# A change to a kernel

A Trainium2 kernel in Tile. Each change is traced through the code before it is run; then its result is given, and at the end why.

## The inputs

From the reference program:

~~~python
D_MODEL = 1024
BATCH = 1
SEQ = 512
DEPTH = 1
MEM_LEN = 256
FOX_HEADS = 8
FOX_HEAD_DIM = 64
DSA_HEADS = 8
DSA_HEAD_DIM = 64
IDX_HEADS = 8
IDX_DIM = 64
MEM_HEADS = 4
MEM_HEAD_DIM = 128
BRANCH_WIDTH = 512
N_BRANCHES = 3
D_FF = 2816
ROPE_THETA = 10000.0
Q_BLOCK = 128
TOPK_MAX = 256
EPS = 1e-6
SPLIT_SIZES = (
    BRANCH_WIDTH, BRANCH_WIDTH, BRANCH_WIDTH,
    FOX_HEADS,
    BRANCH_WIDTH, DSA_HEAD_DIM, DSA_HEAD_DIM,
    IDX_HEADS * IDX_DIM, IDX_DIM, IDX_HEADS,
    BRANCH_WIDTH,
    N_BRANCHES * D_MODEL,
)
SPLIT_POINTS = tuple(int(v) for v in np.cumsum(SPLIT_SIZES)[:-1])
D_IN = int(sum(SPLIT_SIZES))
D_MIX = D_MODEL
C_CONV = D_MIX // 2
C_POOL = D_MIX - C_CONV
CONV_HEADS = 8
CONV_WIDTH = 31
POOL_WINDOWS = (2, 4, 8, 16)
N_POOL_GROUPS = len(POOL_WINDOWS)
POOL_GROUP = C_POOL // N_POOL_GROUPS
D_IN_2 = 2 * C_CONV + C_POOL
D_FF_2 = ((8 * D_MODEL // 3 + 255) // 256) * 256
RMS_EPS = 1e-6
LN_EPS = 1e-5
_drawn_inputs = setup_inputs
def setup_inputs(seed=0):
    out = dict(first_inputs(seed))
    for name, value in second_inputs(seed + 1).items():
        if name != "x":
            out[name + "_2"] = value
    return out
def setup_inputs(seed=0):
    import zlib
    import numpy as np
    out = dict(_drawn_inputs(seed))
    spreads = {}
    factors = {'ffn1_norm': 4.72,
     'mix_norm': 4.511,
     'mem_norm': 8.0,
     'fox_q_norm': 8.0,
     'fox_k_norm': 8.0,
     'dsa_q_norm': 8.0,
     'dsa_k_norm': 8.0,
     'mem_q_norm': 8.0,
     'mem_k_norm': 8.0,
     'ffn2_norm': 6.614,
     'b_in_2': 38.186,
     'b_dw_2': 20.163,
     'ln_g_2': 84.683,
     'ln_b_2': 200.0,
     'g_mix_2': 8.0,
     's_pool_2': 8.0,
     'g_ffn_2': 8.0}
    for name, (base, spread) in spreads.items():
        noise = np.random.default_rng([zlib.crc32(name.encode()), seed]).standard_normal(out[name].shape)
        drawn = base * np.exp(spread * noise) if base else spread * noise
        out[name] = __import__('jax').numpy.asarray(drawn.astype(out[name].dtype))
    for name, factor in factors.items():
        out[name] = (out[name] * factor).astype(out[name].dtype)
    return out
~~~

## The kernel

This version passes the check below. Parts that the changes do not touch are left out, as marked.

~~~python
import heapq
from contextlib import ExitStack
import numpy as np
import concourse.bass as bass
import concourse.tile as tile
from concourse import mybir
from concourse._compat import with_exitstack
F32 = mybir.dt.float32
F32R = mybir.dt.float32r
BF = mybir.dt.bfloat16
I32 = mybir.dt.int32
AF = mybir.ActivationFunctionType
ALU = mybir.AluOpType
AX = mybir.AxisListType
P = 128
S = 512
NT = S // P
D = 1024
KB = D // P
FF = 2816
MEM = 256
EPS = 1e-6
LN_EPS = 1e-5
NEG = -1e30
FILL = -3.0e38
TAKEN = -3.3e38
KSEL = 128
CW = 31
RAW = 2
N_PE = 8
N_POOL = 5
DEPTH = 4
ORDER2 = (0, 5, 1, 4, 2, 3)
YB = 3
T2 = 2
RATIO = 1.05
CHUNKS = (8, 8, 6)
O_FQ, O_FK, O_FV, O_FF, O_DQ, O_DK, O_IQ, O_IK, O_MQ, O_G = (
    0, 512, 1024, 1536, 1544, 2056, 2184, 2696, 2768, 3280)
class Later:
    def __init__(self):
        self.now = 0.0
        self.queue = []
        self.n = 0
    def __call__(self, delay, fn, *a):
        self.n += 1
        heapq.heappush(self.queue, (self.now + delay, self.n, fn, a))
    def advance(self, c):
        end = self.now + (c or 0)
        while self.queue and self.queue[0][0] <= end:
            t, _, fn, a = heapq.heappop(self.queue)
            self.now = max(self.now, t)
            fn(*a)
        self.now = end
    def every(self, period, g):
        def go():
            if next(g, self) is not self:
                self(period, go)
        self(0, go)
    def settle(self):
        while self.queue:
            _, _, fn, a = heapq.heappop(self.queue)
            fn(*a)
later = Later()
class Parts:
    def __init__(self, tiles):
        self.tiles = tiles
    def __getitem__(self, ix):
        n = self.tiles[0].shape[1]
        return self.tiles[ix[1] // n][:, ix[1] % n]
def drain(g):
    for c in g:
        later.advance(c)
def ahead(g, time):
    while time > 0:
        c = next(g)
        later.advance(c)
        time -= c
def weave(main, fill, ratio):
    owed = 0.0
    for c in main:
        later.advance(c)
        owed += ratio * c
        while owed > 0 and fill is not None:
            t = next(fill, None)
            if t is None:
# ... lines 87 to 90 left out
            owed -= t
            later.advance(t)
    if fill is not None:
        drain(fill)
def chain(*gs):
    for g in gs:
        yield from g
@with_exitstack
def block_pair(ctx: ExitStack, tc: tile.TileContext, I, out, dbg=None):
    nc = tc.nc
    dbg = dbg or {}
    later.__init__()
    consts = ctx.enter_context(tc.tile_pool(name="consts", bufs=1))
    wpool = ctx.enter_context(tc.tile_pool(name="wpool", bufs=3))
    small = ctx.enter_context(tc.tile_pool(name="small", bufs=2))
    psum = ctx.enter_context(tc.tile_pool(name="psum", bufs=1, space=bass.MemoryType.PSUM))
    ctx.enter_context(tc.manual_schedule())
    W = {n: (I[n][0] if len(I[n].shape) > 1 else I[n]) for n in I}
    def bank(i, dtype=F32):
        return psum.tile([P, 512], dtype, name=f"bk{i}", tag=f"b{i}", bufs=1)
    def mm(o, l, r, start, stop):
        nc.tensor.matmul(o, l, r, start=start, stop=stop, skip_group_check=True)
    def act(o, i, f=AF.Copy, **k):
        nc.scalar.activation(o, i, f, **k)
    def tt(o, a, b, op, eng=None):
        (eng or nc.vector).tensor_tensor(out=o, in0=a, in1=b, op=op)
    def stt(o, a, s, b, op0, op1):
        nc.vector.scalar_tensor_tensor(o, a, s, b, op0=op0, op1=op1)
    def f(x):
        return x.bitcast(F32)
    plan = []
    def plan_cols(w, r0, nk, pieces, n):
        for s in range(0, nk, n):
            plan.append([(w, r0 + (s * P), min(n, nk - s), c0, cn) for c0, cn in pieces])
    def plan_T(w, r0, nk, c0, cols, n=4):
        for c in range(c0, c0 + cols, 256):
            plan_cols(w, r0, nk, [(c, 256)], n)
    for c in range(4):
        plan_T(W["w_mem_kv"], 0, KB, c * 256, 256)
    def plan_ffn(g, u, d, final=False):
        b0 = 0
        for n in CHUNKS:
            for j in range(b0, b0 + n, 2):
                plan_T(g, 0, KB, j * P, 256)
                plan_T(u, 0, KB, j * P, 256)
            if final and n == CHUNKS[-1]:
                plan_T(d, b0 * P, n - 2, 0, D)
                for c in (0, 512):
# ... lines 139 to 151 left out
    def plan_branch(b, c):
        plan_T(wi, 0, KB, O_G + b * D + c, 512)
        plan_T(W["w_branch"][b], 0, 4, c, 512)
# ... lines 155 to 162 left out
    plan_ffn(W["ffn2_w_gate"], W["ffn2_w_up"], W["ffn2_w_down"])
    for j in ORDER2:
        if j < 4:
            plan_cols(W["w_in_2"], 0, KB, [(512 + P * j, P), (P * j, P)], 4)
# ... lines 167 to 171 left out
    raws, parts = {}, {}
    lo_eng = [None]
    st = {"dma": 0, "prep": 0, "use": 0}
    def w_dma(i):
        t = wpool.tile([P, 4, 256], F32, name="raw", tag="raw", bufs=RAW)
        c = 0
        nk = plan[i][0][2]
        if plan[i][0][4] == 512:
            t = t.rearrange("p (a b) c -> p a (b c)", b=2)
        for w, r0, nk, c0, cn in plan[i]:
            nc.sync.dma_start(t[:, :nk, c:c + cn],
                              w[r0:r0 + nk * P, c0:c0 + cn].rearrange("(k p) c -> p k c", p=P))
            c += cn
        raws[i] = (t, nk, c)
    def w_prep(i):
        t, nk, c = raws.pop(i)
        hi = wpool.tile([P, 4, 256], F32R, name="whi", tag="whi", bufs=3)
        lo = wpool.tile([P, 4, 256], F32R, name="wlo", tag="wlo", bufs=3)
        if c == 512:
            hi = hi.rearrange("p (a b) c -> p a (b c)", b=2)
            lo = lo.rearrange("p (a b) c -> p a (b c)", b=2)
        act(hi[:, :nk, :c], t[:, :nk, :c])
        tt(lo[:, :nk, :c], t[:, :nk, :c], f(hi)[:, :nk, :c], ALU.subtract, lo_eng[0])
        parts[i] = (hi, lo)
    def w_ahead(n):
        while st["prep"] < min(st["use"] + n, len(plan)):
            if st["dma"] <= st["prep"]:
                w_dma(st["dma"])
                st["dma"] += 1
            w_prep(st["prep"])
            st["prep"] += 1
            while st["dma"] < min(st["prep"] + RAW, len(plan)):
                w_dma(st["dma"])
                st["dma"] += 1
    def w_next():
        w_ahead(3)
        r = parts.pop(st["use"])
        st["use"] += 1
        return r
    io = consts.tile([P, P], I32, name="io")
    nc.gpsimd.iota(io, pattern=[[1, P]], base=0, channel_multiplier=-1)
    ident = consts.tile([P, P], F32, name="ident")
    nc.vector.tensor_scalar(ident, io, 0.0, None, op0=ALU.is_equal)
    mhalf = consts.tile([P, 32], F32, name="mhalf")
    nc.gpsimd.memset(mhalf, -0.5)
    ones = consts.tile([P, P], F32, name="ones")
    nc.vector.memset(ones, 1.0)
    h = consts.tile([P, KB, S], F32, name="h")
    aH = consts.tile([P, KB, S], F32R, name="aH")
    aL = consts.tile([P, KB, S], F32R, name="aL")
    acc = consts.tile([P, S], F32, name="acc")
    R = consts.tile([P, S], F32, name="R")
    rt = consts.tile([P, NT], F32, name="rt")
    def rstd(o, s, n, eps, k):
        ms = small.tile([P, 32], F32, name="ms")
        nc.vector.tensor_scalar(ms[:, :k], s, 1.0 / n, eps, op0=ALU.mult, op1=ALU.add)
        nc.gpsimd.tensor_tensor(out=o, in0=ms[:, :k], in1=mhalf[:, :k], op=ALU.pow)
    kvx = tc.tile_pool(name="kv", bufs=1, side="right")
    kvp = kvx.__enter__()
    kmT = kvp.tile([P, 4, MEM], F32, name="kmT")
    vm = kvp.tile([P, 2, 512], F32, name="vm")
    pre = tc.tile_pool(name="pre", bufs=1)
    pp = pre.__enter__()
    memt = pp.tile([P, 2, D], F32, name="memt")
    xt = pp.tile([P, NT, D], F32, name="xt")
    rows0 = pp.tile([16, P], F32, name="rows0")
    rows1 = pp.tile([60, P], F32, name="rows1")
    rows2 = pp.tile([4 * CW, P], F32, name="rows2")
    col_of = {}
    def load_rows(t, names, eng, c):
        r = 0
        for n in names:
            k = W[n].shape[0] // P
            eng.dma_start(t[r:r + k], W[n].rearrange("(k p) -> k p", p=P))
            for i in range(k):
                col_of[n, i] = (c, r + i)
            r += k
    cols0 = consts.tile([P, 16], F32, name="cols0")
    cols = consts.tile([P, 60], F32, name="cols")
    wd = consts.tile([P, 4 * CW], F32, name="wd")
    def col(n, k):
        c, r = col_of[n, k]
        return c[:, r:r + 1]
# ... lines 255 to 262 left out
    load_rows(rows1, ("mix_norm", "ffn2_norm", "g_mix_2", "g_ffn_2", "b_in_2", "b_dw_2",
                      "ln_g_2", "ln_b_2", "s_pool_2"), nc.gpsimd, cols)
    nc.gpsimd.dma_start(rows2, W["w_dw_2"].rearrange("t (c p) -> (t c) p", p=P))
    def bcast_row(n, hd, pool):
        t = pool.tile([P, hd], F32, name=f"bc_{n}")
        nc.gpsimd.dma_start(t, bass.AP(tensor=W[n].tensor, offset=W[n].offset, ap=[[0, P], [1, hd]]))
        return t
    g_fq = bcast_row("fox_q_norm", 64, pp)
# ... lines 271 to 276 left out
    pos = consts.tile([P, NT], I32, name="pos")
    nc.gpsimd.dma_start(pos, I["positions"][0].rearrange("(t p) -> p t", p=P))
    bk = bank(7)
    nc.tensor.transpose(bk[:, :16], rows0, ident[:16, :16])
    nc.vector.tensor_copy(cols0, bk[:, :16])
    mH = pp.tile([P, KB, MEM], F32R, name="mH")
    mL = pp.tile([P, KB, MEM], F32R, name="mL")
# ... lines 284 to 289 left out
    for k in range(KB):
        s = mb[k // 2][:, (k % 2) * MEM:(k % 2 + 1) * MEM]
        act(mH[:, k], s, scale=col("mem_norm", k))
        stt(mL[:, k], s, col("mem_norm", k), f(mH)[:, k], ALU.mult, ALU.subtract)
    msq = pp.tile([P, D], F32, name="msq")
    mss = pp.tile([P, 8], F32, name="mss")
    mrt = consts.tile([P, 2], F32, name="mrt")
    def x_transpose():
        for k in range(KB):
# ... lines 299 to 301 left out
            act(aH[:, k], b, scale=col("ffn1_norm", k))
            stt(aL[:, k], b, col("ffn1_norm", k), f(aH)[:, k], ALU.mult, ALU.subtract)
            nc.vector.tensor_copy(h[:, k], b)
            if k == 3:
# ... lines 306 to 312 left out
    def tok_tile(name, bufs=1):
        return tok_pool[0].tile([P, NT, 256], F32, name=name, tag=name, bufs=bufs)
    def dense_tok(nk, lhs, ntok, ncol, banks, evac):
        nh = nk // 2
        bs = [bank(banks[i % len(banks)]) for i in range(ntok // 2)]
        for s in range(2):
            hi, lo = w_next()
            for t in range(ntok):
                o = bs[t // 2][:, (t % 2) * 256:(t % 2) * 256 + ncol]
                ts = slice(t * P, (t + 1) * P)
                for kk in range(nh):
                    k = s * nh + kk
                    mm(o, lhs[0][:, k, ts], hi[:, kk, :ncol], k == 0 and t % 2 == 0, False)
                    mm(o, lhs[0][:, k, ts], lo[:, kk, :ncol], False, False)
                    mm(o, lhs[1][:, k, ts], hi[:, kk, :ncol], False, k == nk - 1)
                if s and t % 2 == 1 and evac:
                    evac(t // 2, bs[t // 2].rearrange("p (t c) -> p t c", t=2))
                yield nh * 3 * 109
        return bs
    def norm_stages(xs, sqt, y, nt, nh, hd):
        n = nt * nh
        w = slice(0, nh * hd)
        rs = small.tile([P, 32], F32, name="rs")
        def a():
            act(sqt[:, :nt, w], xs[:, :nt, w], AF.Square)
        def b():
            ss = small.tile([P, 32], F32, name="ss")
            nc.vector.tensor_reduce(out=ss[:, :n].rearrange("p (t n) -> p t n", t=nt),
                                    in_=sqt[:, :nt, w].rearrange("p t (n d) -> p t n d", d=hd),
                                    op=ALU.add, axis=AX.X)
            rstd(rs[:, :n], ss[:, :n], hd, EPS, n)
        def c():
            rs3 = rs[:, :n].rearrange("p (t n) -> p t n", t=nt)
            tt(y[:, :nt, w].rearrange("p t (n d) -> p t n d", d=hd),
               xs[:, :nt, w].rearrange("p t (n d) -> p t n d", d=hd),
               rs3[:, :, :, None].to_broadcast([P, nt, nh, hd]), ALU.mult)
        return a, b, c
    def to_T(src, dst, nt, bk_i, eng, gain=None):
        b = bank(bk_i)
        for t in range(nt):
            nc.tensor.transpose(b[:, t * P:(t + 1) * P], src[t] if isinstance(src, list) else src[:, t], ident)
        if eng == "act":
            act(dst, b[:, :nt * P], scale=1.0 if gain is None else gain)
        elif gain is None:
            nc.vector.tensor_copy(dst, b[:, :nt * P])
        else:
            nc.vector.tensor_scalar(dst, b[:, :nt * P], gain, None, op0=ALU.mult)
# ... lines 360 to 362 left out
            def ev(i, b, c=c, xs=xs):
                for t in range(2):
                    dst = xs[:, t] if c < 2 else vm[:, t, (c - 2) * 256:(c - 1) * 256]
                    act(dst, b[:, t], scale=mrt[:, t:t + 1])
# ... lines 367 to 379 left out
                def fin(c=c, y=y):
                    for j in range(2):
                        to_T(y[:, :2, j * P:(j + 1) * P], kmT[:, 2 * c + j], 2, 6 + j, "act")
                later(8000, fin)
    gpair = pp.tile([P, 2, P], F32, name="gpair")
    gcols = consts.tile([P, 2], F32, name="gcols")
    gfx, gmx = gcols[:, 0:1], gcols[:, 1:2]
    def const_cols():
        b = bank(6)
        nc.tensor.transpose(b[:, :60], rows1, ident[:60, :60])
        nc.tensor.transpose(b[:, P:P + 4 * CW], rows2, ident[:4 * CW, :4 * CW])
        nc.vector.tensor_copy(cols, b[:, :60])
        nc.vector.tensor_copy(wd, b[:, P:P + 4 * CW])
    def gain_pairs():
        for e in range(2):
            stt(gpair[:, 0, e * 64:(e + 1) * 64], g_fq, 0.125, g_fk, ALU.mult, ALU.mult)
        stt(gpair[:, 1], g_mq, 128.0 ** -0.5, g_mk, ALU.mult, ALU.mult)
    def gain_cols():
        b = bank(7)
        for e in range(2):
            nc.tensor.transpose(b[:, e * P:(e + 1) * P], gpair[:, e], ident)
            nc.vector.tensor_copy(gcols[:, e:e + 1], b[:, e * P:e * P + 1])
# ... lines 402 to 406 left out
    identr = consts.tile([P, P], F32R, name="identr")
    act(identr, ident)
    identb = consts.tile([P, P], BF, name="identb")
    nc.vector.tensor_copy(identb, ident)
    tri = consts.tile([P, P], F32, name="tri")
    nc.vector.tensor_scalar(tri, io, 0.0, None, op0=ALU.is_ge)
    cmaskb = consts.tile([P, P], BF, name="cmaskb")
# ... lines 414 to 419 left out
    MAGIC = 1.5 * 2.0 ** 23
    cosd = consts.tile([P, NT, 32], F32, name="cosd")
    sind = consts.tile([P, NT, 2, 32], F32, name="sind")
    def rope_tables():
        with tc.tile_pool(name="rt", bufs=1) as rp:
            posf = rp.tile([P, NT], F32, name="posf")
            nc.vector.tensor_copy(posf, pos)
            inv = rp.tile([P, 32], F32, name="inv")
            for i in range(32):
                nc.gpsimd.memset(inv[:, i:i + 1], float(np.float32(10000.0 ** (-(2 * i) / 64))))
            ang = rp.tile([P, NT, 32], F32, name="ang")
            for t in range(NT):
                nc.vector.tensor_scalar(ang[:, t], inv, posf[:, t:t + 1], None, op0=ALU.mult)
            n = rp.tile([P, NT, 32], F32, name="n")
# ... lines 434 to 445 left out
    rope_tables()
    def dense_T(nk, rhs, outs, evac=None):
        n = min(4, nk) if nk != 6 else 3
        for s in range(nk // n):
            hi, lo = w_next()
            last = (s + 1) * n == nk
            groups = [range(n)] if not last or n <= 2 else [range(n - 2), range(n - 2, n)]
            for g in groups:
                for m in range(2):
                    for kk in g:
                        k = s * n + kk
                        cs = slice(m * P, (m + 1) * P)
                        mm(outs[m], hi[:, kk, cs], rhs[0][:, k], k == 0, False)
                        mm(outs[m], hi[:, kk, cs], rhs[1][:, k], False, False)
                        mm(outs[m], lo[:, kk, cs], rhs[0][:, k], False, k == nk - 1)
                        if kk % 2 and kk != g[-1]:
                            yield 2 * 3 * 216
                    if evac and k == nk - 1:
                        evac(m, outs[m])
                    yield (2 - len(g) % 2) * 3 * 216
    def stats_a():
        b = bank(6)
        for t in range(NT):
            mm(b[:, t:t + 1], acc[:, t * P:(t + 1) * P], ones[:, 0:1], True, True)
        rstd(rt, b[:, :NT], D, EPS, NT)
    def bcast_r(b):
        for t in range(NT):
            mm(b[:, t * P:(t + 1) * P], rt[:, t:t + 1].to_broadcast([P, P]), ident, True, True)
    def stats_b():
        b = bank(7)
        bcast_r(b)
        act(R, b)
    def h_add(m, b, scale, gain):
        stt(h[:, m], b, scale, h[:, m], ALU.mult, ALU.add)
        if gain is None:
            return
        act(aH[:, m], h[:, m], scale=col(gain, m))
        if m == 0:
            act(acc, h[:, m], AF.Square)
        else:
            sq = scratch[0]()
            act(sq, h[:, m], AF.Square)
            tt(acc, acc, sq, ALU.add, nc.gpsimd)
        stt(aL[:, m], h[:, m], col(gain, m), f(aH)[:, m], ALU.mult, ALU.subtract)
    bi = [0]
    scratch = [None]
    def next_banks(n=6):
        a = (bi[0] + 1) % n
        bi[0] = (bi[0] + 2) % n
        return a, bi[0]
    def rot(n=6):
        bi[0] = (bi[0] + 1) % n
        return bank(bi[0])
    def ffn(first, scale, gain, down=None, beside=None):
        with tc.tile_pool(name="ffn", bufs=2, reuse_waits="tile") as fp:
            b0 = 0
            scratch[0] = lambda: fp.tile([P, S], F32, name="t", tag="t", bufs=2)
            for ci, n in enumerate(CHUNKS):
                hH = fp.tile([P, 8, S], F32R, name="hH", bufs=1)
                hL = fp.tile([P, 8, S], F32R, name="hL", bufs=1)
                for j in range(0, n, 2):
                    G = [rot(), rot()]
                    drain(dense_T(KB, (aH, aL), G))
                    U = [rot(), rot()]
# ... lines 510 to 516 left out
                    for m in range(2):
                        t = fp.tile([P, S], F32, name="t", tag="t")
                        tt(t, G[m], R, ALU.mult)
                        s = fp.tile([P, S], F32, name="s")
                        act(s, t, AF.Silu)
                        p = fp.tile([P, S], F32, name="p")
# ... lines 523 to 525 left out
                    for m in range(2):
                        t = fp.tile([P, S], F32, name="t", tag="t")
# ... lines 528 to 548 left out
    with tc.tile_pool(name="mix", bufs=1, reuse_waits="tile") as mp:
        tok_pool[0] = mp
        scratch[0] = lambda: mp.tile([P, S], F32, name="sq", tag="p", bufs=4)
        def slot(i, shape, dtype, name):
            return mp.tile(shape, dtype, name=name, tag=f"s{i}")
        four = [P, 4, S]
        xd = mp.tile([P, NT, 208], F32, name="xd")
        dkT = mp.tile([P, S], F32, name="dkT")
        ikT = slot("D", [P, S], F32, "ikT")
        iqT = slot("A", four, F32, "iqT")
        work = [mp.tile([P, (t + 1) * P], F32, name=f"work{t}") for t in range(NT)]
        cosq = mp.tile([P, NT, 2, 32], F32, name="cosq")
        sinq = mp.tile([P, NT, 2, 32], F32, name="sinq")
        cosi = cosd[:, :, None, :].to_broadcast([P, NT, 2, 32])
        def ev_tok(dst):
            def ev(i, b):
                for t in range(2):
                    d = dst(2 * i + t)
                    act(d, b[:, t, :d.shape[-1]], scale=rt[:, 2 * i + t:2 * i + t + 1])
            return ev
        def rope_sin(y, tmp, nh, sn):
            y4 = y[:, :, :nh * 64].rearrange("p t (n e d) -> p t n e d", e=2, d=32)
            t4 = tmp[:, :, :nh * 64].rearrange("p t (n e d) -> p t n e d", e=2, d=32)
            for e in range(2):
                tt(t4[:, :, :, e], y4[:, :, :, 1 - e],
                   sn[:, :, e][:, :, None, :].to_broadcast([P, y.shape[1], nh, 32]), ALU.mult, nc.gpsimd)
        def rope_cos(y, o, nh, cs=None, hs=slice(0, NT)):
            n = y.shape[1]
            if cs is None:
                tt(o[:, :, :nh * 64].rearrange("p t (m d) -> p t m d", d=32),
                   y[:, :, :nh * 64].rearrange("p t (m d) -> p t m d", d=32),
                   cosd[:, hs][:, :, None, :].to_broadcast([P, n, nh * 2, 32]), ALU.mult)
            else:
                tt(o[:, :, :nh * 64].rearrange("p t (n d) -> p t n d", d=64),
                   y[:, :, :nh * 64].rearrange("p t (n d) -> p t n d", d=64),
                   cs.rearrange("p t e d -> p t (e d)")[:, :, None, :].to_broadcast([P, n, nh, 64]), ALU.mult)
        ready = {}
        def want(n, *cs):
            if not all((n, c) in ready for c in cs):
                print("early", n)
                later.settle()
        def proj_tok(name, dstT, c, gain, roped, nh=4, hd=64, norm=True, banks=(0, 1)):
            xs = tok_tile("xs")
            y = {}
            def half(i):
                hs = slice(2 * i, 2 * i + 2)
                x2 = xs[:, hs]
                def y2():
                    if i not in y:
                        y[i] = mp.tile([P, 2, 256], F32, name="y", tag="yh", bufs=YB)
                    return y[i]
                def tmp():
                    return mp.tile([P, 2, 256], F32, name="t2", tag="t2", bufs=T2)
                if norm:
                    fns = []
                    def na():
                        fns.extend(norm_stages(x2, tmp(), y2(), 2, nh, hd))
                        fns[0]()
# ... lines 607 to 615 left out
                    def ra():
                        tm.append(tmp())
                        rope_sin(src(), tm[0], 4, (sinq if q else sind)[:, hs])
                    def rb():
                        rope_cos(src(), y2(), 4, cosq[:, hs] if q else None, hs)
                    def rc():
                        tt(y2(), y2(), tm[0], ALU.add)
# ... lines 623 to 628 left out
            def ev(i, b):
                ev_tok(lambda t: xs[:, t])(i, b)
                dl["d"] = half(i)
            def fin(j=0):
                to_T([y[t // 2][:, t % 2, j * P:(j + 1) * P] for t in range(NT)], dstT[:, 2 * c + j], NT, 5, "act" if j else "dve", gain)
                if j == 0:
                    later(1300, fin, 1)
                else:
                    ready[name, c] = True
            yield from dense_tok(KB, (aH, aL), NT, 256, banks, ev)
            later(dl["d"] + 2000, fin)
        c_t = mp.tile([P, NT, 8], F32, name="c_t")
        iw = mp.tile([P, NT, 8], F32, name="iw")
# ... lines 642 to 645 left out
            def ev():
                for i in range(2):
                    ev_tok(lambda t: xd[:, t])(i, bs[i].rearrange("p (t c) -> p t c", t=2))
# ... lines 649 to 655 left out
        sm8 = lambda n: small.tile([P, NT, 8], F32, name=n, bufs=1)
        lf = sm8("lf")
        def d1():
            d["tm"] = mp.tile([P, NT, 64], F32, name="dsq", tag="p", bufs=4)
# ... lines 660 to 673 left out
        def d2():
            d["y"] = mp.tile([P, NT, P], F32, name="dy", tag="p", bufs=4)
            ss = small.tile([P, 32], F32, name="ss")
            nc.vector.tensor_reduce(out=ss[:, :NT], in_=d["tm"], op=ALU.add, axis=AX.X)
            d["rs"] = small.tile([P, 32], F32, name="rs")
# ... lines 679 to 691 left out
        def d3():
            tt(d["ll"], d["ll"], d["dd"], ALU.add)
            nc.vector.tensor_scalar(lf, d["fz"], 0.0, None, op0=ALU.min)
            tt(lf, lf, d["ll"], ALU.subtract)
            y = d["y"]
            tt(y[:, :, :64], xd[:, :, 0:64], d["rs"][:, :NT, None].to_broadcast([P, NT, 64]), ALU.mult)
            tt(y[:, :, :64], y[:, :, :64], g_dk[:, None, :].to_broadcast([P, NT, 64]), ALU.mult)
            d["z"] = mp.tile([P, NT, P], F32, name="dz", tag="p", bufs=4)
            rope_sin(y, d["z"], 2, sind)
        def d4():
            y = d["y"]
            rope_cos(y, y, 2)
            tt(y, y, d["z"], ALU.add)
            d["zz"] = mp.tile([P, 2, NT, P], F32, name="dzz", tag="PT")
            z2 = y.rearrange("p t (n d) -> p t n d", d=64)
            for e in range(2):
                nc.vector.tensor_copy(d["zz"][:, e].rearrange("p t (r d) -> p t r d", d=64),
                                      z2[:, :, e:e + 1].to_broadcast([P, NT, 2, 64]))
        def d5():
            to_T(d["zz"][:, 0], dkT, NT, 4, "act")
            to_T(d["zz"][:, 1], ikT, NT, 5, "dve")
            b = bank(7)
            for t in range(NT):
                for s in range(t + 1):
                    mm(b[:, t * 8:(t + 1) * 8], tri if s == t else ones, lf[:, s], s == 0, s == t)
            nc.vector.tensor_copy(c_t, b[:, :32].rearrange("p (t n) -> p t n", t=NT))
# ... lines 718 to 720 left out
        V = slot("B", [P, NT, 512], F32, "V")
        mqT = slot("C", four, F32, "mqT")
        def fox_v():
            for c in range(2):
                yield from dense_tok(KB, (aH, aL), NT, 256, (0, 1),
                                     ev_tok(lambda t: V[:, t, c * 256:(c + 1) * 256]))
        def mem_q():
            for c in range(2):
                yield from proj_tok("mq", mqT, c, gmx, None, nh=2, hd=128)
        def idx_units():
            for t in range(NT):
                n = (t + 1) * P
                for hd in range(8):
# ... lines 734 to 736 left out
                    rl = mp.tile([P, S], F32, name="rl", tag="p", bufs=4)
# ... lines 738 to 747 left out
        def topk():
            for i in range(KSEL // 8):
                m8 = [small.tile([P, 8], F32, name=f"m8{t}") for t in range(NT)]
# ... lines 751 to 766 left out
        def attention(*kinds):
            units = [(kind[1:], hd, t) for kind in kinds for hd in kind[0] for t in range(NT)]
            live = {}
            PT = {}
            def s0(i):
# ... lines 772 to 775 left out
                nm = small.tile([P, 1], F32, name="nm", bufs=4)
# ... lines 777 to 779 left out
                else:
                    pt = mp.tile([P, S], F32, name="pe", tag="p", bufs=4)
# ... lines 782 to 784 left out
            def s1(i):
                (nkeys, _, mx, _), hd, t = units[i]
                n = nkeys(t)
                b, nm = live[i]
                l = small.tile([P, 1], F32, name="l", bufs=4)
                pt = b if mx else mp.tile([P, S], F32, name="pe", tag="p", bufs=4)
                act(pt[:, :n], b[:, :n], AF.Exp, bias=nm, scale=-1.0 if mx else 1.0, accum_out=l)
                live[i] = (pt, l)
            def s2(i):
                pt, l = live[i]
                n = units[i][0][0](units[i][2])
                rl = small.tile([P, 1], F32, name="rl1", bufs=4)
                nc.vector.reciprocal(rl, l)
                nc.vector.tensor_scalar(pt[:, :n], pt[:, :n], rl, None, op0=ALU.mult)
            def s3(i):
                (nkeys, *_), hd, t = units[i]
                pt, l = live[i]
                nk = nkeys(t) // P
                b = bank(4)
                for k in range(nk):
                    nc.tensor.transpose(b[:, k * P:(k + 1) * P], pt[:, k * P:(k + 1) * P], ident)
                live[i] = b
            def s4(i):
                (nkeys, *_), hd, t = units[i]
                nk = nkeys(t) // P
                b = live.pop(i)
                if hd not in PT:
                    PT[hd] = mp.tile([P, NT, S], F32, name="PT", tag="PT")
                act(PT[hd][:, :nk, t * P:(t + 1) * P], b[:, :nk * P].rearrange("p (k q) -> p k q", k=nk))
            N = len(units)
# ... lines 815 to 830 left out
        def split_out(pair, b, oH, oL):
            act(oH[:, pair], b)
            tt(oL[:, pair], b, f(oH)[:, pair], ALU.subtract)
        obank = {}
        def causal_pv(val, fin):
            def pv(hd, PT):
                pair, s = divmod(hd, 2)
                if s == 0:
                    obank[pair] = bank(6 + pair % 2)
                b = obank[pair]
                for k in range(NT):
                    mm(b[s * 64:(s + 1) * 64, k * P:], val(hd, k), PT[:, k, k * P:], k == 0, k == NT - 1)
                if s == 1:
                    fin(pair, b)
            return pv
# ... lines 846 to 849 left out
        def fox_qk():
            for c in range(2):
                yield from proj_tok("fq", fqT, c, gfx, None)
                yield from proj_tok("fk", fkT, c, None, None)
        def mem_qk_mm(hd, t, o):
            mm(o, mqT[:, hd, t * P:(t + 1) * P], kmT[:, hd], True, True)
        def mem_pv(hd, PT):
            b = bank(6 + hd % 2)
            for k in range(2):
                mm(b, vm[:, k, hd * P:(hd + 1) * P], PT[:, k], k == 0, k == 1)
            split_out(hd, b, ocH, ocL)
# ... lines 861 to 869 left out
        def two_banks():
            if fill_banks[0]:
                return [bank(i) for i in fill_banks[0]]
            return [rot(4), rot(4)]
        def gate_cols(z):
            for c in range(2):
                def ev(m, b):
                    tt(z[:, 2 * c + m], b, R, ALU.mult)
                    act(z[:, 2 * c + m], z[:, 2 * c + m], AF.Tanh, scale=0.5)
                yield from dense_T(KB, (aH, aL), two_banks(), ev)
        def branch_cols(z, half, first, oH, oL, done=None):
            for c in range(2):
                def ev(m, b):
                    j = 2 * c + m
                    if first:
                        stt(merged[half][:, j], z[:, j], 1.0, b, ALU.add, ALU.mult)
                    else:
                        stt(z[:, j], z[:, j], 1.0, b, ALU.add, ALU.mult)
                        tt(merged[half][:, j], merged[half][:, j], z[:, j], ALU.add, nc.gpsimd)
                        if done:
                            later(2500, done, half, j)
                yield from dense_T(4, (oH, oL), two_banks(), ev)
        def branch_c():
            for half in range(2):
                z = slot("I", four, F32, "zc")
                yield from gate_cols(z)
                yield from branch_cols(z, half, True, ocH, ocL)
        kvx2 = tc.tile_pool(name="kv2", bufs=1, side="right", reuse_waits="tile")
        kp2 = kvx2.__enter__()
        aq = kp2.tile([P, 2, 2, S], F32R, name="aq")
        def fox_aug():
            tar = mp.tile([P, NT, 2, 2, P], F32R, name="tar", tag="PT")
            flat = tar.rearrange("p a b c d -> p (a b c d)")
            z = mp.tile([P, S], F32, name="zero", tag="p", bufs=4)
# ... lines 904 to 909 left out
            nl = small.tile([P, NT, 8], F32, name="nl")
            nc.vector.tensor_scalar(nl, c_t, -1.0, None, op0=ALU.mult)
            n4 = nl.rearrange("p t (s n) -> p t s n", s=2)
            for s in range(2):
                for q, src in ((0, c4), (1, n4)):
                    o = 0 if q == 0 else 2
                    act(v[:, :, q, s, :, o], src[:, :, s])
                    tt(v[:, :, q, s, :, o + 1], src[:, :, s], f(v[:, :, q, s, :, o]), ALU.subtract)
                    for e in range(2):
                        act(v[:, :, q, s, :, 2 - o + e], one[:, :, s])
            def fin():
                for q in range(2):
                    for s in range(2):
                        b = bank(6 + s, F32R)
                        for t in range(NT):
                            nc.tensor.transpose(b[:, t * P:(t + 1) * P], tar[:, t, q, s], identr)
                        act(aq[:, q, s], f(b))
                ready["aq", 0] = True
# ... lines 928 to 933 left out
        def fox_qk_mm(hd, t, o):
            r0 = (hd % 2) * 64
            n = (t + 1) * P
            qs = slice(t * P, n)
            a0 = 32 * (hd % 4)
            mm(o, fqT[r0:r0 + 64, hd // 2, qs], fkT[r0:r0 + 64, hd // 2, :n], True, False)
            mm(o, aq[a0:a0 + 4, 0, hd // 4, qs], aq[a0:a0 + 4, 1, hd // 4, :n], False, False)
            mm(o[:, t * P:], identb, cmaskb, False, True)
# ... lines 942 to 944 left out
        def dsa_q():
            for c in range(2):
                yield from proj_tok("dq", dqT, c, None, "q")
# ... lines 948 to 953 left out
        def fox_out(pair, b):
            act(oaF[:, pair], b)
            if pair == 3:
                oa.append(slot("B", four, F32R, "oaH"))
                oa.append(slot("F", four, F32R, "oaL"))
                for j in range(4):
                    act(oa[0][:, j], oaF[:, j])
                    tt(oa[1][:, j], oaF[:, j], f(oa[0])[:, j], ALU.subtract)
        def branch_a():
            yield from dsa_q()
            yield from gate_cols(za)
            while not oa:
                yield 0
            yield from branch_cols(za, 0, False, *oa)
            z = slot("E", four, F32, "za2")
            yield from gate_cols(z)
            yield from branch_cols(z, 1, False, *oa)
        def dsa_qk_mm(hd, t, o):
            r0 = (hd % 2) * 64
            n = (t + 1) * P
            if hd == 0 and t == 0:
                want("dq", 0, 1)
                drain(background)
            mm(o, dqT[r0:r0 + 64, hd // 2, t * P:n], dkT[r0:r0 + 64, :n], True, True)
        ob = []
        def dsa_out(pair, b):
            if pair == 0:
                ob.append(slot("G", four, F32R, "obH"))
                ob.append(slot("D", four, F32R, "obL"))
            split_out(pair, b, *ob)
# ... lines 984 to 992 left out
        def mg_split(half, j):
            if j == 0:
                mgH[half] = slot("BI"[half], four, F32R, f"mgH{half}")
                mgL[half] = slot("FH"[half], four, F32R, f"mgL{half}") if half == 0 else slot("E", four, F32R, "mgL1")
            act(mgH[half][:, j], merged[half][:, j])
            tt(mgL[half][:, j], merged[half][:, j], f(mgH[half])[:, j], ALU.subtract)
        for half in range(2):
            z = slot("E", four, F32, "zb") if half == 0 else mp.tile(four, F32, name="zb1", tag="PT")
# ... lines 1001 to 1008 left out
    T_PE, T_POOL = list(range(N_PE)), list(range(N_PE, N_PE + N_POOL))
    T_DVE = list(range(N_PE + N_POOL, CW))
    dgx = tc.tile_pool(name="dg", bufs=1, side="right", reuse_waits="tile")
    dgp = dgx.__enter__()
    dgH = dgp.tile([P, N_PE, 4, P], F32R, name="dgH")
    dgL = dgp.tile([P, N_PE, 4, P], F32R, name="dgL")
    wdh = dgp.tile([P, 4 * CW], F32R, name="wdh")
    act(wdh, wd)
    wdl = dgp.tile([P, 4 * CW], F32, name="wdl")
    tt(wdl, wd, f(wdh), ALU.subtract)
    def diagonals():
        n = 0
        for tap in T_PE:
            for j in range(4):
                c = tap * 4 + j
                act(dgH[:, tap, j], ident, scale=f(wdh)[:, c:c + 1])
                act(dgL[:, tap, j], ident, scale=wdl[:, c:c + 1])
                n += 1
                if n % 4 == 0:
                    yield
        yield
# ... lines 1030 to 1034 left out
    PADU, PADP = 32, 16
    with tc.tile_pool(name="b2", bufs=1, reuse_waits="tile") as bp:
        u = bp.tile([P, 4, PADU + S], F32, name="u")
        pz = bp.tile([P, 4, PADP + S], F32, name="pz", tag="pz")
        pa = bp.tile([P, 4, S], F32, name="pa")
        v = pa
        sgs, uhl = {}, {}
        nc.gpsimd.memset(u[:, :, :PADU], 0.0)
        nc.gpsimd.memset(pz[:, :, :PADP], 0.0)
        om = bp.tile([P, P], F32, name="om")
        nc.gpsimd.memset(om, 1.0 / 512)
        wp = bp.tile([P, 4, P], F32, name="wp", tag="pr", bufs=2)
        nc.sync.dma_start(wp, W["w_pool_2"].rearrange("n g h -> g n h"))
        wpH = bp.tile([P, 4, P], F32R, name="wpH")
        wpL = bp.tile([P, 4, P], F32R, name="wpL")
        act(wpH, wp)
        tt(wpL, wp, f(wpH), ALU.subtract)
        icf = bp.tile([P, 16], F32, name="icf")
        nc.gpsimd.iota(icf, pattern=[[1, 16]], base=1, channel_multiplier=0, allow_small_or_imprecise_dtypes=True)
        icnt = bp.tile([P, 4, 16], F32, name="icnt")
        for j, w in enumerate((2, 4, 8, 16)):
            nc.vector.tensor_scalar(icnt[:, j], icf, float(w), None, op0=ALU.min)
        nc.vector.reciprocal(icnt, icnt)
        tmp = lambda: bp.tile([P, S], F32, name="tb", tag="tb", bufs=3)
        convB = {}
        scratch[0] = tmp
        def win(t, j, tap):
            s0 = PADU - (CW - 1) + tap
            return t[:, j, s0:s0 + S]
        def wcol(tap, j):
            return wd[:, tap * 4 + j:tap * 4 + j + 1]
        def rot4():
            return rot(4)
        def u_ev(j, o):
            t = tmp()
            tt(t, o[0], R, ALU.mult)
            sg = bp.tile([P, S], F32, name="sg", tag="sgl", bufs=2)
            act(sg, t, AF.Sigmoid, bias=col("b_in_2", 4 + j))
            t = tmp()
            tt(t, o[1], R, ALU.mult)
            stt(u[:, j, PADU:], t, col("b_in_2", j), sg, ALU.add, ALU.mult)
            uhl[j] = bp.tile([P, 2, PADU + S], F32R, name="uhl", tag="uhl", bufs=2)
            act(uhl[j][:, 0], u[:, j])
            tt(uhl[j][:, 1], u[:, j], f(uhl[j])[:, 0], ALU.subtract)
        begun = set()
        def conv_pe(j):
            b = bank(4 + j % 2)
            uH, uL = uhl[j][:, 0], uhl[j][:, 1]
            for i, tap in enumerate(T_PE):
                s0 = PADU - (CW - 1) + tap
                mm(b, dgH[:, tap, j], uH[:, s0:s0 + S], i == 0, False)
                mm(b, dgH[:, tap, j], uL[:, s0:s0 + S], False, False)
                mm(b, dgL[:, tap, j], uH[:, s0:s0 + S], False, i == N_PE - 1)
            act(pa[:, j], b, AF.Identity, bias=col("b_dw_2", j))
            begun.add(j)
        def conv_pool():
            for j in range(4):
                while j not in begun:
                    yield
                for tap in T_POOL:
                    pr = bp.tile([P, S], F32, name="pr", tag="pr", bufs=2)
                    act(pr, win(u, j, tap), scale=wcol(tap, j))
                    tt(pa[:, j], pa[:, j], pr, ALU.add, nc.gpsimd)
                    yield
        def conv_dve():
            for j in range(4):
                while j not in uhl:
                    yield
                b = [bank(6), bank(7)]
                for i, tap in enumerate(T_DVE):
                    if i < 2:
                        nc.vector.tensor_scalar(b[i % 2], win(u, j, tap), wcol(tap, j), None, op0=ALU.mult)
                    else:
                        stt(b[i % 2], win(u, j, tap), wcol(tap, j), b[i % 2], ALU.mult, ALU.add)
                    yield
                while j not in begun:
                    yield
                for i in range(2):
                    tt(v[:, j], b[i], v[:, j], ALU.add)
                    yield
        def steps(g, n):
            for _ in range(n):
                next(g, None)
        def pool_ev(c, o):
            for m in range(2):
                j = 2 * c + m
                t = tmp()
                tt(t, o[m], R, ALU.mult)
                act(pz[:, j, PADP:], t, AF.Identity, bias=col("b_in_2", 8 + j))
        yp = [bp.tile([P, 4, S], F32R, name="ypH"), bp.tile([P, 4, S], F32R, name="ypL")]
        ys = {}
        def pool_mean(j):
            w = (2, 4, 8, 16)[j]
            cur = pz[:, j]
            sh = 1
            while sh < w:
                nx = bp.tile([P, PADP + S], F32, name="pw", tag="pw", bufs=2)
                lo = 2 * sh - 1
                tt(nx[:, lo:], cur[:, lo:], cur[:, lo - sh:PADP + S - sh], ALU.add, nc.gpsimd)
                cur = nx
                sh *= 2
            def fin():
                y = tmp()
                ct = bp.tile([P, 16], F32, name="ct", tag="ct", bufs=2)
                stt(y, cur[:, PADP:], 1.0 / w, pz[:, j, PADP:], ALU.mult, ALU.subtract)
                tt(ct, cur[:, PADP:PADP + 16], icnt[:, j], ALU.mult)
                tt(y[:, :16], ct, pz[:, j, PADP:PADP + 16], ALU.subtract)
                yy = bp.tile([P, 2, S], F32R, name="yy", tag="yy", bufs=2)
                yH, yL = yy[:, 0], yy[:, 1]
                act(yH, y)
                tt(yL, y, f(yH), ALU.subtract)
                ys[j] = yH, yL
                later(4000, pool_mm, j)
            later(1500 * {2: 1, 4: 2, 8: 3, 16: 4}[w], fin)
        def pool_mm(j):
            yH, yL = ys[j]
            b = bank(4 + j % 2)
            mm(b, wpH[:, j], yH, True, False)
            mm(b, wpH[:, j], yL, False, False)
            mm(b, wpL[:, j], yH, False, True)
            act(yp[0][:, j], b, scale=col("s_pool_2", j))
            stt(yp[1][:, j], b, col("s_pool_2", j), f(yp[0])[:, j], ALU.mult, ALU.subtract)
        cd, cp = conv_dve(), conv_pool()
        for i, j in enumerate(ORDER2):
            o1 = [rot4(), rot4()]
            g = dense_T(KB, (aH, aL), o1)
            if i == 0:
# ... lines 1162 to 1164 left out
                continue
            if i == 1:
                ahead(g, 5000)
                stats_b()
                u_ev(0, o0)
                later(5000, conv_pe, 0)
                later(5000, later.every, 750, cd)
                later(8500, later.every, 2500, cp)
            drain(g)
            if j < 4:
                u_ev(j, o1)
                later(7000, conv_pe, j)
            else:
                c = j - 4
                pool_ev(c, o1)
                for e in range(2):
                    later(1500 + 1500 * e, pool_mean, 2 * c + e)
        yc = [bp.tile([P, 4, S], F32R, name="ycH", tag="pz"), Parts([bp.tile([P, 2, S], F32R, name=f"ycL{i}", tag="uhl", bufs=2) for i in range(2)])]
        def ln_mean():
            b = bank(4)
            for j in range(4):
                mm(b, om, v[:, j], j == 0, j == 3)
            for j in range(4):
                tt(v[:, j], v[:, j], b, ALU.subtract)
                act(u[:, j, PADU:], v[:, j], AF.Square)
        def ln_var():
            b = bank(5)
            for j in range(4):
                for t in range(NT):
                    mm(b[:, t:t + 1], u[:, j, PADU + t * P:PADU + (t + 1) * P], ones[:, 0:1], j == 0 and t == 0, j == 3)
            rstd(rt, b[:, :NT], 512, LN_EPS, NT)
        def ln_out():
            b = bank(6)
            bcast_r(b)
            for j in range(4):
                tt(v[:, j], v[:, j], b, ALU.mult)
                t = tmp()
                act(t, v[:, j], AF.Silu, scale=col("ln_g_2", j), bias=col("ln_b_2", j))
                act(yc[0][:, j], t)
                tt(yc[1][:, j], t, f(yc[0])[:, j], ALU.subtract)
        def conv_end():
            drain(cp)
            drain(cd)
        later(12000, conv_end)
        later(13000, ln_mean)
        later(16500, ln_var)
        later(19500, ln_out)
        for c in range(4):
            drain(dense_T(4, yp, [rot4(), rot4()], lambda m, b: h_add(2 * c + m, b, 1.0, None)))
        later.settle()
        for c in range(4):
            drain(dense_T(4, yc, [rot4(), rot4()], lambda m, b: h_add(2 * c + m, b, 1.0, "g_ffn_2")))
    dgx.__exit__(None, None, None)
    if "h4" in dbg:
        nc.sync.dma_start(dbg["h4"], h)
    with tc.tile_pool(name="last", bufs=1, side="right", reuse_waits="tile") as lp:
        hr = lp.tile([P, NT, D], F32, name="hr")
        gf = lp.tile([P, D], F32, name="gf")
        nc.sync.dma_start(gf, bass.AP(tensor=W["g_final_2"].tensor, offset=W["g_final_2"].offset,
                                      ap=[[0, P], [1, D]]))
        def to_tok():
            stats_b()
            for k in range(KB):
                b = bank(6 + k % 2)
                for t in range(NT):
                    nc.tensor.transpose(b[:, t * P:(t + 1) * P], h[:, k, t * P:(t + 1) * P], ident)
                act(hr[:, :, k * P:(k + 1) * P], b.rearrange("p (t c) -> p t c", t=NT))
        def down(ci, n, hH, hL, lastc):
            if not lastc:
                for c in range(4):
                    def ev(i, b):
                        d = hr[:, 2 * i:2 * i + 2, c * 256:(c + 1) * 256]
                        tt(d, b, d, ALU.add)
                    drain(dense_tok(n, (hH, hL), NT, 256, next_banks(), ev))
                return
# ... lines 1240 to 1242 left out
            for c in range(4):
                hi, lo = w_next()
                for t in range(NT):
                    if c % 2 == 0:
# ... lines 1247 to 1249 left out
                    for k in range(n0):
                        mm(o, hH[:, k, ts], hi[:, k], k == 0 and c % 2 == 0, False)
                        mm(o, hH[:, k, ts], lo[:, k], False, False)
                        mm(o, hL[:, k, ts], hi[:, k], False, False)
            ws = [w_next(), w_next()]
            pend = []
            for t in range(NT):
                ts = slice(t * P, (t + 1) * P)
                fs = lp.tile([P, D], F32, name="fs", bufs=2)
                fss = small.tile([P, 2], F32, name="fss")
                frt = small.tile([P, 1], F32, name="frt")
                for a in range(2):
                    hi, lo = ws[a]
                    o = bs[t, a]
                    for k in range(2):
                        mm(o, hH[:, n0 + k, ts], hi[:, k], False, False)
                        mm(o, hH[:, n0 + k, ts], lo[:, k], False, False)
                        mm(o, hL[:, n0 + k, ts], hi[:, k], False, k == 1)
                    d = hr[:, t, a * 512:(a + 1) * 512]
                    tt(d, o, d, ALU.add)
                    act(fs[:, a * 512:(a + 1) * 512], d, AF.Square, accum_out=fss[:, a:a + 1])
                for fn in pend:
                    fn()
                tt(fss[:, 0:1], fss[:, 0:1], fss[:, 1:2], ALU.add)
                rstd(frt, fss[:, 0:1], D, EPS, 1)
                def fin(t=t, fs=fs, frt=frt):
                    for a in range(2):
                        cs = slice(a * 512, (a + 1) * 512)
                        stt(fs[:, cs], hr[:, t, cs], frt, gf[:, cs], ALU.mult, ALU.mult)
                        nc.sync.dma_start(out[0, t * P:(t + 1) * P, cs], fs[:, cs])
# ... lines 1280 to 1282 left out
_INS = ['x', 'mem', 'positions', 'ffn1_norm', 'ffn1_w_gate', 'ffn1_w_up', 'ffn1_w_down', 'mix_norm', 'mem_norm',
# ... lines 1284 to 1287 left out
_OUTS = [((1, 512, 1024), 'float32')]
def kernel(**inputs):
# ... lines 1290 to 1296 left out
    for name in _INS:
        a = _np.ascontiguousarray(inputs[name])
        arrays[f"in_{name}_dram"] = a
        args[name] = nc.dram_tensor(f"in_{name}_dram", a.shape, _mybir.dt.from_np(a.dtype),
                                    kind="ExternalInput").ap()
    outs = []
    for i, (shape, dtype) in enumerate(_OUTS):
        dt = _mybir.dt.from_np(_np.dtype(dtype))
        outs.append(nc.dram_tensor(f"out_{i}_dram", shape, dt, kind="ExternalOutput").ap())
    with _tile.TileContext(nc) as tc:
        block_pair(tc, args, outs[0])
    r = _run(nc, [arrays], core_ids=[0])
    got = tuple(r.results[0][f"out_{i}_dram"] for i in range(len(_OUTS)))
    return got[0]
~~~

## The check

Each version is built for the chip and then run in the instruction-level simulator with its race detector on. The run must end, and the outputs must be finite and agree with the reference within bounds. A version can fail by a data race, a semaphore race, a deadlock, NaN or inf, wrong values, a read of memory that it has not written, or a refusal by the build. The simulator fills memory that was never written with NaN and refuses most reads of bytes that still belong to an earlier tile. Tile gives a tile its slot at its first write; tiles of one tag take their slots in the order in which the code first writes them, while other ready work may be reordered; a deadlock over slots is found when the kernel is built.

## Change 1, to the kernel above

~~~diff
--- before.py
+++ after.py
@@ -30,7 +30,10 @@
 N_PE = 8
 N_POOL = 5
 DEPTH = 4
-ORDER2 = (0, 5, 1, 4, 2, 3)
+ORDER2 = (0, 1, 5, 2, 3, 4)
+PD, PP, PM, PE3 = 1000, 3000, 4000, 10400
+L2 = (5000, 9000, 12500, 17000)
+LO2 = 2
 YB = 3
 T2 = 2
 RATIO = 1.05
@@ -191,7 +194,8 @@
             hi = hi.rearrange("p (a b) c -> p a (b c)", b=2)
             lo = lo.rearrange("p (a b) c -> p a (b c)", b=2)
         act(hi[:, :nk, :c], t[:, :nk, :c])
-        tt(lo[:, :nk, :c], t[:, :nk, :c], f(hi)[:, :nk, :c], ALU.subtract, lo_eng[0])
+        eng = nc.gpsimd if lo_eng[0] and i % lo_eng[0] == 0 else None
+        tt(lo[:, :nk, :c], t[:, :nk, :c], f(hi)[:, :nk, :c], ALU.subtract, eng)
         parts[i] = (hi, lo)
     def w_ahead(n):
         while st["prep"] < min(st["use"] + n, len(plan)):
@@ -1056,7 +1060,7 @@
             nc.vector.tensor_scalar(icnt[:, j], icf, float(w), None, op0=ALU.min)
         nc.vector.reciprocal(icnt, icnt)
         tmp = lambda: bp.tile([P, S], F32, name="tb", tag="tb", bufs=3)
-        convB = {}
+        lo_eng[0] = LO2
         scratch[0] = tmp
         def win(t, j, tap):
             s0 = PADU - (CW - 1) + tap
@@ -1122,7 +1126,7 @@
                 tt(t, o[m], R, ALU.mult)
                 act(pz[:, j, PADP:], t, AF.Identity, bias=col("b_in_2", 8 + j))
         yp = [bp.tile([P, 4, S], F32R, name="ypH"), bp.tile([P, 4, S], F32R, name="ypL")]
-        ys = {}
+        ys, pooled = {}, set()
         def pool_mean(j):
             w = (2, 4, 8, 16)[j]
             cur = pz[:, j]
@@ -1144,7 +1148,7 @@
                 act(yH, y)
                 tt(yL, y, f(yH), ALU.subtract)
                 ys[j] = yH, yL
-                later(4000, pool_mm, j)
+                later(PM, pool_mm, j)
             later(1500 * {2: 1, 4: 2, 8: 3, 16: 4}[w], fin)
         def pool_mm(j):
             yH, yL = ys[j]
@@ -1152,6 +1156,7 @@
             mm(b, wpH[:, j], yH, True, False)
             mm(b, wpH[:, j], yL, False, False)
             mm(b, wpL[:, j], yH, False, True)
+            pooled.add(j)
             act(yp[0][:, j], b, scale=col("s_pool_2", j))
             stt(yp[1][:, j], b, col("s_pool_2", j), f(yp[0])[:, j], ALU.mult, ALU.subtract)
         cd, cp = conv_dve(), conv_pool()
@@ -1168,17 +1173,19 @@
                 stats_b()
                 u_ev(0, o0)
                 later(5000, conv_pe, 0)
-                later(5000, later.every, 750, cd)
-                later(8500, later.every, 2500, cp)
+                later(5000, later.every, PD, cd)
+                later(8500, later.every, PP, cp)
             drain(g)
             if j < 4:
                 u_ev(j, o1)
-                later(7000, conv_pe, j)
+                later(7000 if j < 3 else PE3, conv_pe, j)
             else:
                 c = j - 4
                 pool_ev(c, o1)
                 for e in range(2):
-                    later(1500 + 1500 * e, pool_mean, 2 * c + e)
+                    later(600 + 1500 * e, pool_mean, 2 * c + e)
+        while len(pooled) < 4 or len(begun) < 4:
+            later.advance(500)
         yc = [bp.tile([P, 4, S], F32R, name="ycH", tag="pz"), Parts([bp.tile([P, 2, S], F32R, name=f"ycL{i}", tag="uhl", bufs=2) for i in range(2)])]
         def ln_mean():
             b = bank(4)
@@ -1205,15 +1212,16 @@
         def conv_end():
             drain(cp)
             drain(cd)
-        later(12000, conv_end)
-        later(13000, ln_mean)
-        later(16500, ln_var)
-        later(19500, ln_out)
+        later(L2[0], conv_end)
+        later(L2[1], ln_mean)
+        later(L2[2], ln_var)
+        later(L2[3], ln_out)
         for c in range(4):
             drain(dense_T(4, yp, [rot4(), rot4()], lambda m, b: h_add(2 * c + m, b, 1.0, None)))
         later.settle()
         for c in range(4):
             drain(dense_T(4, yc, [rot4(), rot4()], lambda m, b: h_add(2 * c + m, b, 1.0, "g_ffn_2")))
+    lo_eng[0] = None
     dgx.__exit__(None, None, None)
     if "h4" in dbg:
         nc.sync.dma_start(dbg["h4"], h)
~~~

### Trace

1. The hunks in order.
- `ORDER2` becomes (0, 1, 5, 2, 3, 4). It drives the weight plan for `w_in_2` and the block-2 loop. New delays: `PD, PP, PM, PE3, L2, LO2`.
- `w_prep`: the `lo` subtract goes to GpSimd for even plan index `i` while `lo_eng[0]` is set. Tags `raw`, `whi`, `wlo`; output dtype F32R.
- `convB` is removed; `lo_eng[0] = 2` inside pool `b2`.
- `pooled`, a Python set, is filled in `pool_mm`. `PM` = 4000 as before.
- `cd` period 750 to 1000 (banks 6, 7, `v`); `cp` period 2500 to 3000 (tag `pr`, `pa`).
- `conv_pe(3)` delay 10400 (bank 5, tag `uhl`); `pool_mean` delay 600 + 1500e (tags `pw`, `yy`, `tb`, `ct`).
- A new wait loop before `yc`; `L2` delays for `conv_end` and the three `ln` stages; `lo_eng[0] = None` after the block.

2. The clock. `tc.manual_schedule()` is in force, so the traced order matters. One `dense_T(8, ...)` yields 2 strips × 2 m × 2 × 1296 = 10368 =: T. Lines 1162 to 1164 are left out; time 0 is the start of i=1. `ahead(g, 5000)` takes four yields, 5184, where `u_ev(0)` runs. `conv_pe(0)` and `cd` start at 10184, `cp` at 13684.
- i=1 (j=1) ends 10368: `u_ev(1)`, `conv_pe(1)` at 17368.
- i=2 (j=5) ends 20736: `pool_mean(2)` 21336, `pool_mean(3)` 22836.
- i=3 (j=2) ends 31104: `u_ev(2)`, `conv_pe(2)` 38104.
- i=4 (j=3) ends 41472: `u_ev(3)`, `conv_pe(3)` 51872.
- i=5 (j=4) ends 51840: `pool_mean(0)` 52440, `pool_mean(1)` 53940.

3. Plan against use. Both loops read `ORDER2`, the plan with `[(512 + P * j, P), (P * j, P)]` for j < 4. The j ≥ 4 branch is left out. i=0 is still j=0, which `u_ev(0, o0)` assumes, and i=1 is now a `u` block, handled by `if j < 4`. Banks: `rot4` gives `o0` two of banks 0 to 3 and `o1` the other two; `u_ev(0, o0)` is traced at 5184, before i=2 reopens them. Consistent on the printed lines.

4. Tag `uhl`, 2 slots. Does `uhl[2]` or `uhl[3]` get written before the slot's last reader is traced? `uhl[0]` is read at 10184, `uhl[1]` at 17368. `uhl[2]` is written at 31104, `uhl[3]` at 41472, after `conv_pe(2)` at 38104. `ycL0/1` are first written in `ln_out`, after `conv_pe(3)`, which `len(begun) < 4` forces out. Every reuse follows its reader.

5. Order of writes to `pa`, alias `v`. `act(pa[:, j], b, AF.Identity, ...)` overwrites, so it must precede the adds. `conv_pool` has `while j not in begun: yield`; `conv_dve` has the same guard before `tt(v[:, j], b[i], v[:, j], ALU.add)`. `begun.add(j)` follows the act. Reads of `u[:, j]` are guarded by `j not in uhl` in `conv_dve` and by `j not in begun` in `conv_pool`; `uhl[j]` is set after the `stt` into `u`. The adds commute, and Tile orders them by dependency.

6. `cd` by hand. `T_DVE` has 31 − 13 = 18 taps plus 2 adds, 20 ticks per j. j=0: 10184 to 29184. j=1: 30184 to 49184. j=2: from 50184. `cp` does 5 ticks per j at 3000: j=0 13684 to 25684, j=1 to 40684, j=2 to 55684, j=3 from 58684. Could `drain(cd)` spin on a guard? All four are in `begun` before `conv_end`, so no guard loops. Its bare yields give `advance(None)`, where `c or 0` is 0.

7. Banks 6 and 7 are held through each j. Who else opens them in that window? `stats_a` opens bank 6 at an unprinted point before `stats_b`; `stats_b` opens bank 7 at 5184, before `cd` starts. `ln_out` opens bank 6 after `conv_end` has drained `cd`. `conv_pe` and `pool_mm` use banks 4 and 5, and each writes and evacuates inside one call, so the tiles follow each other: bank 4 at 10184, 29836, 38104, 57940; bank 5 at 17368, 32836, 51872, 60940.

8. Pooling tags. `pw` has 2 slots. `pool_mean(2)` writes 3 tiles A, B, A; its `fin` reads the last at 21336 + 4500 = 25836. `pool_mean(3)` at 22836 writes B, then A: that second tile needs slot A while its reader `fin(2)` is traced later. Is this a slot deadlock? GpSimd would wait at the second add for VectorE's `stt` and `ct` reads in `fin(2)`. The spacing of the two calls, 1500, and of `fin`, 4500, is unchanged from the passing version; only the work between differs.

9. That work, 22836 to 25836, must not need GpSimd. New there: `lo` on GpSimd. `w_next` runs at 20736 and 25920 (strip starts); events at 22836 and 25836 fire inside the advance between them, so no `w_prep` lies in the window. `cp` ticks: 22684 (before) and 25684 (inside). At 25684 `act(pr)` takes a `pr` slot whose reader, the add of 19684, precedes the blocked add, so ScalarE proceeds. Its GpSimd add to `pa[:, 0]` queues behind the block. VectorE in the window has `cd` taps only, reading `u` and banks 6, 7; the adds into `v[:, 0]` come at 28184, after `fin(2)`. `y = tmp()` reuses a `tb` slot from `u_ev(1)` or `pool_ev`, long read. So VectorE reaches `fin(2)`, releases A, and no cycle forms.

10. Second pair. `pool_mean(0)` writes one `pw` tile, `fin(0)` at 53940; `pool_mean(1)` at 53940 was queued earlier, so it runs first and its second tile waits for `fin(0)`, traced immediately after with nothing between. `yy`: written 25836, 28836, read 29836, 32836; then 53940, 56940, read 57940, 60940. Two live at most. The wait loop ends near 61340.

11. `ycH` shares tag `pz` with one slot. The last `pz` reader is `fin(1)` at 56940; `ycH` is first written in `ln_out`. `yp` is fully written before its `dense_T`, by `len(pooled) < 4`. `yp` passes take 4 × 5184 = 20736; `conv_end` at +5000, `ln_mean` +9000, `ln_var` +12500, `ln_out` +17000 keep their order, and `settle` precedes `yc` use. `ln_mean` overwrites `u` only after both drains.

12. GpSimd `lo`. Operands `raw`, `whi`, `wlo` are all SBUF, so the Trainium skill page "PSUM — Partial Sum Buffer", which bars GpSimd from PSUM, is satisfied. Each core stays on its own partitions and Tile adds the waits. The output is F32R; whether GpSimd may write it, the Trainium skill does not say, and no printed GpSimd line writes F32R. Unprinted lines setting `lo_eng[0]` to an engine would break `i % lo_eng[0]`; they are not shown. At 31104 a GpSimd `lo` queues after adds already freed by `fin(2)`.

13. Forecast. No printed line yields a race, stale read or cycle. The riskiest access is the second `pw` write of `pool_mean(3)`, closed by `fin(2)`'s `stt(y, cur[:, PADP:], ...)` being reachable without GpSimd. The open risks are a slot deadlock at build, then refusal of the F32R GpSimd write. A pass is expected.

Verdict before the run: it passes the check (chance of passing: 66 in 100).

### Result

The version passed the check.

## Why change 1 passed

A near version read memory that it had not written, or went out of bounds:

~~~text
RuntimeError: Attempt to read data for sbuf tensor ypH_10673 (id: 1516) accessed memory that's potentially conflicting with
  - s_10350 (line 524, id: 1466)
  - t_10632 (line 506, id: 1505)
~~~

From that version to this one:

~~~diff
--- before.py
+++ after.py
@@ -1127,5 +1127,5 @@
                 act(pz[:, j, PADP:], t, AF.Identity, bias=col("b_in_2", 8 + j))
         yp = [bp.tile([P, 4, S], F32R, name="ypH"), bp.tile([P, 4, S], F32R, name="ypL")]
-        ys = {}
+        ys, pooled = {}, set()
         def pool_mean(j):
             w = (2, 4, 8, 16)[j]
@@ -1157,4 +1157,5 @@
             mm(b, wpH[:, j], yL, False, False)
             mm(b, wpL[:, j], yH, False, True)
+            pooled.add(j)
             act(yp[0][:, j], b, scale=col("s_pool_2", j))
             stt(yp[1][:, j], b, col("s_pool_2", j), f(yp[0])[:, j], ALU.mult, ALU.subtract)
@@ -1184,5 +1185,6 @@
                 for e in range(2):
                     later(600 + 1500 * e, pool_mean, 2 * c + e)
-        later.advance(7000)
+        while len(pooled) < 4 or len(begun) < 4:
+            later.advance(500)
         yc = [bp.tile([P, 4, S], F32R, name="ycH", tag="pz"), Parts([bp.tile([P, 2, S], F32R, name=f"ycL{i}", tag="uhl", bufs=2) for i in range(2)])]
         def ln_mean():
~~~

The exposed place is the first read of `yp`. `ORDER2` now ends with j=4, so the last pooling pair is traced after the loop. With time 0 at the start of i=1, the loop ends at 51840. `pool_mean(1)` runs at 53940, its `fin` at 56940, and `pool_mm(1)`, the only writer of `yp[0][:, 1]`, at 60940. Under the old order that write came at 41104, inside the loop.

The rule comes from the code and the message: a writer must be traced before its reader, because Tile adds no wait for a write that is traced later. `while len(pooled) < 4 or len(begun) < 4: later.advance(500)` holds the trace until 61340. `pooled.add(j)` stands in the same call as the `act` and `stt` into `yp`.

The near version's `later.advance(7000)` stops at 58840, which is 2100 short. `dense_T(4, yp, ...)` has one strip, and its first group covers k = 0, 1, so `mm(outs[m], hi[:, kk, cs], rhs[0][:, k], ...)` reads `ypH[:, 1]` before any yield. The message names `ypH_10673` against `s_10350` and `t_10632`, likely earlier `ffn` tiles that held those bytes. It gives no block index, so block 1 is likely, by the count. On a chip such a read would likely feed stale bytes into `h` (not run).

The trace in hindsight. One detail of step 1 is false: it lists `LO2` among the new delays, but `LO2` is the modulus in `i % lo_eng[0]`. Step 11 decided it, with "`yp` is fully written before its `dense_T`, by `len(pooled) < 4`", on the times 60940 and 61340 from step 10. Step 13 ranked the second `pw` write as riskiest, while the near run failed on the `yp` read.

The result settles that the build finds no slot deadlock over `pw`, accepts the F32R `lo` write on GpSimd, and meets no engine value in `i % lo_eng[0]`. That write on a chip is not run.

Steps 2, 3, 7 and 12 rested on left-out lines: the i=0 body, the j ≥ 4 plan, the place of `stats_a`, and other settings of `lo_eng`.

To carry over. When a change reorders blocks or retimes deferred callbacks in a kernel traced through a delay queue, add up the whole delay chain of each tile's last writer and compare it with the trace time of the first reader. Check whether a flag set by the writer or only a fixed advance holds that reader back.
